# A change to a kernel

A Trainium2 kernel in Tile for eight cores. Each change is traced through the code before it is run; then its result is given, and at the end why.

## The inputs

From the reference program:

~~~python
D_MODEL = 1024
BATCH = 1
SEQ = 256
DEPTH = 2
D_MIX = D_MODEL
CONV_DIM = D_MIX // 4
CONV_K = 3
MLA_HEADS = 8
MLA_NOPE = 64
MLA_ROPE = 32
MLA_V = 64
MLA_Q_RANK = 384
MLA_KV_RANK = 256
LRU_DIM = D_MIX // 4
LRU_BLOCKS = 4
LRU_BW = LRU_DIM // LRU_BLOCKS
LRU_CONV_K = 4
LRU_C = 8.0
ROPE_THETA = 10000.0
Q_BLOCK = 128
D_FF = 3584
N_EXPERTS = 8
TOP_K = 2
N_DENSE = (DEPTH + 1) // 2
N_MOE = DEPTH // 2
DN_ALPHA = (2.0 * DEPTH) ** 0.25
DN_BETA = (8.0 * DEPTH) ** -0.25
LN_EPS = 1e-5
RMS_EPS = 1e-6
IN_SPLITS = (CONV_DIM, CONV_DIM, CONV_DIM, MLA_Q_RANK, MLA_KV_RANK, MLA_ROPE, LRU_DIM, LRU_DIM)
D_IN = sum(IN_SPLITS)
MIX_SPLITS = (CONV_DIM, MLA_HEADS * MLA_V, LRU_DIM)
kernel_name = "hymba_style_conv_mla_rglru_moe_encoder"
~~~

The reference program's inputs, by name, type and shape, before any split over the cores:

~~~text
x: bfloat16 [1, 256, 1024]
ln_in_g: bfloat16 [1024]
ln_in_b: bfloat16 [1024]
w_in: bfloat16 [2, 1024, 1952]
conv_w: bfloat16 [2, 3, 256]
q_norm_g: bfloat16 [2, 384]
w_uq: bfloat16 [2, 384, 768]
kv_norm_g: bfloat16 [2, 256]
w_ukv: bfloat16 [2, 256, 1024]
lru_conv_w: bfloat16 [2, 4, 256]
lru_conv_b: bfloat16 [2, 256]
lru_wa: bfloat16 [2, 2, 4, 64, 64]
lru_ba: bfloat16 [2, 2, 256]
lru_wi: bfloat16 [2, 2, 4, 64, 64]
lru_bi: bfloat16 [2, 2, 256]
lru_lam: bfloat16 [2, 2, 256]
mix_norm_g: bfloat16 [2, 1024]
w_out: bfloat16 [2, 1024, 1024]
ln1_g: bfloat16 [2, 1024]
ln1_b: bfloat16 [2, 1024]
dense_w_gate: bfloat16 [1, 1024, 3584]
dense_w_up: bfloat16 [1, 1024, 3584]
dense_w_down: bfloat16 [1, 3584, 1024]
moe_w_router: bfloat16 [1, 1024, 8]
moe_w_gate: bfloat16 [1, 8, 1024, 3584]
moe_w_up: bfloat16 [1, 8, 1024, 3584]
moe_w_down: bfloat16 [1, 8, 3584, 1024]
ln2_g: bfloat16 [2, 1024]
ln2_b: bfloat16 [2, 1024]
~~~

## The kernel

This version passes the check below. Parts that the changes do not touch are left out, as marked.

~~~python
import ml_dtypes
import numpy as np
from concourse import bass, mybir
F32 = mybir.dt.float32
F16 = mybir.dt.float16
BF16 = mybir.dt.bfloat16
I32 = mybir.dt.int32
ALU = mybir.AluOpType
AF = mybir.ActivationFunctionType
AX = mybir.AxisListType
GROUPS = [list(range(8))]
ALL8 = ("core_a", "core_b", "hbm")
ALPHA = float((2.0 * 2) ** 0.25)
SCALE = float(96 ** -0.5)
def input_shard_spec():
    return {
        "x": (None, ALL8, None),
        "conv_w": (None, None, ALL8),
        "w_uq": (None, None, ALL8),
        "w_ukv": (None, None, ALL8),
        "lru_wa": (None, None, ("core_a", "core_b"), None, "hbm"),
        "lru_wi": (None, None, ("core_a", "core_b"), None, "hbm"),
# ... lines 23 to 48 left out
def kernel(tc, ins, outs):
    nc = tc.nc
    V, S, G, T, Q = nc.vector, nc.scalar, nc.gpsimd, nc.tensor, nc.sync
    out = outs[0]
    cnp, hnp, bnp = _consts()
    cdr = nc.inline_tensor(cnp, "k_const_f32")
    hdr = nc.inline_tensor(hnp, "k_const_f16")
    bdr = nc.inline_tensor(bnp, "k_const_bf16")
    pid, gpid = Q.partition_id(), G.partition_id()
    own32 = pid * 32
    oth32 = (pid // 2) * 64 + (32 - (pid % 2) * 32)
    def sync_dep(a, b):
        tc.add_manual_dep(
            a.ins, b.ins.name,
            mybir.DependencyInfo(mybir.DependencyClass.Sync, mybir.DependencyReason.DATA),
            reason="pacing",
        )
    from contextlib import ExitStack
    with ExitStack() as es:
        wp = es.enter_context(tc.sbuf_pool(name="wp", bufs=1))
        cp = es.enter_context(tc.sbuf_pool(name="cp", bufs=1))
        bk = es.enter_context(tc.sbuf_pool(name="bk", bufs=1))
        pp = es.enter_context(tc.psum_pool(name="pp", bufs=7))
        pw = es.enter_context(tc.psum_pool(name="pw", bufs=1))
        def ps(dt=F32, n=512):
            return pp.tile([128, n], dt, name="psb", tag="psb")
        mxs = ExitStack()
        wk = mxs.enter_context(tc.sbuf_pool(name="mx", bufs=1))
        def r128(ap):
            return ap.rearrange("(k c) -> k c", c=128)
        xin = cp.tile([32, 1024], BF16, name="xin")
        Q.dma_start(out=xin[:], in_=ins["x"][0])
        identb = cp.tile([128, 128], BF16, name="identb")
        Q.dma_start(out=identb[:], in_=bdr[:, :])
        cones = cp.tile([128, 128], F32, name="cones")
        V.memset(cones[:], 1.0 / 1024)
        pr0 = cp.tile([16, 128], BF16, name="pr0")
        S.dma_start(out=pr0[0:8, :], in_=r128(ins["ln_in_g"][:]))
        S.dma_start(out=pr0[8:16, :], in_=r128(ins["ln_in_b"][:]))
        identh = cp.tile([128, 128], F16, name="identh")
        ones1 = cp.tile([128, 128], F32, name="ones1")
        it16 = cp.tile([128, 256], F16, name="it16")
        iota, tri16 = it16[:, 0:128], it16[:, 128:256]
        rope = wk.tile([128, 512], F32, name="rope")
        ropeo = wk.tile([64, 32], F32, name="ropeo")
        pr = cp.tile([128, 128], BF16, name="pr", tag="pr")
        pr2 = cp.tile([48, 128], BF16, name="pr2")
        epsb = cp.tile([128, 3], F32, name="epsb")
        for i, v in enumerate((1e-5, 1e-6, 1e-18)):
            V.memset(epsb[:, i:i + 1], v)
        V.memset(rope[0:64, 0:256], SCALE)
        V.memset(pr[:], 0.0)
        V.memset(pr2[:], 0.0)
        state = {"gate": None}
        def gate(*insts):
            state["gate"] = insts
        def ld(out_ap, in_ap, q=None):
            d = (q or Q).dma_start(out=out_ap, in_=in_ap)
            for g_ in state["gate"] or ():
                sync_dep(d, g_)
            return d
        W = [dict() for _ in range(2)]
        def load_lat(l, parts=(0, 1)):
            win = ins["w_in"][l].rearrange("(k p) c -> p k c", p=128)
            W[l].setdefault("lat", [])
            for i in parts:
                t = wp.tile([128, 4, 704], BF16, name="lat%d_%d" % (l, i), tag="D%d" % (3 + i))
                ld(t[:, :, 0:672], win[:, 4 * i:4 * i + 4, 768:1440], Q)
                W[l]["lat"].append(t)
        def swap_rope(l):
            for t in W[l]["lat"]:
                for i in (G.tensor_copy(t[:, :, 672:688], t[:, :, 656:672]), G.tensor_copy(t[:, :, 688:704], t[:, :, 640:656])):
                    if l:
                        sync_dep(i, state["ln"])
        def load_mixer(l, mid=None):
            w = W[l]
            win = ins["w_in"][l].rearrange("(k p) c -> p k c", p=128)
            z = w["z"] = wk.tile([128, 8, 224], BF16, name="z%d" % l)
            uq_ = w["uq"] = wk.tile([128, 3, 128], BF16, name="uq%d" % l)
            w["ukv"] = wk.tile([128, 2, 128], BF16, name="ukv%d" % l)
            hb = ((pid if l else gpid) % 2) * 32
            def small():
                for nm in ("lru_wa", "lru_wi"):
                    t = wk.tile([96, 2, 32], BF16, name=nm + str(l))
                    w[nm] = t
                    G.memset(t[:], 0.0)
                    src = ins[nm][l, :, 0].rearrange("d r c -> r d c")
                    for r, o in ((0, hb), (64, 32 - hb)):
                        d = ld(t[r:r + 32], src[bass.ds(o, 32)], None if l else G)
                        if not l:
                            sync_dep(d, state["ln"])
                        yield
            w["small"] = small()
            for j, o in ((4, own32 + 1696), (6, oth32 + 1696), (0, own32), (1, own32 + 256), (2, own32 + 512), (3, own32 + 1440)):
                if j == 1 and mid:
                    mid()
                ld(z[:, :, 32 * j:32 * j + 32], win[:, :, bass.ds(o, 32)])
                if j == 0 and mid:
                    for _ in w["small"]:
                        pass
            ld(uq_[:, :, 0:96], ins["w_uq"][l].rearrange("(k p) c -> p k c", p=128))
            ld(w["ukv"][:], ins["w_ukv"][l].rearrange("(k p) c -> p k c", p=128))
            G.tensor_copy(z[:, :, 160:192], z[:, :, 128:160])
            G.tensor_copy(uq_[:, :, 96:112], uq_[:, :, 80:96])
            G.tensor_copy(uq_[:, :, 112:128], uq_[:, :, 64:80])
        def load_wout(l, halves=(0, 1), mid=None):
            wo = ins["w_out"][l]
            W[l].setdefault("out", [])
            for i in halves:
                t = wp.tile([128, 4, 1024], BF16, name="wout%d_%d" % (l, i), tag="D%d" % (5 + i))
                W[l]["out"].append(t)
                if i == 0 and mid:
                    mid(t)
                    continue
                sm_ = W[l]["small"]
                ld(t[0:64], wo[256 + 256 * i:512 + 256 * i].rearrange("(r p) d -> p r d", p=64))
                next(sm_, None)
                next(sm_, None)
                ld(t[64:96], wo[128 * i:128 * i + 128].rearrange("(r p) d -> p r d", p=32))
                next(sm_, None)
                ld(t[96:128], wo[768 + 128 * i:896 + 128 * i].rearrange("(r p) d -> p r d", p=32))
                next(sm_, None)
        load_lat(0)
        swap_rope(0)
        Q.dma_start(out=rope[64:96, :], in_=cdr[64:96, 0:512])
        for j, o in ((0, own32), (2, oth32)):
            lcw_ = ins["lru_conv_w"][:, :, :].rearrange("l k c -> (l k) c")
            Q.dma_start(out=pr2[0:8, 32 * j:32 * j + 32], in_=lcw_[:, bass.ds(o, 32)])
            Q.dma_start(out=pr2[8:10, 32 * j:32 * j + 32], in_=ins["lru_conv_b"][:, bass.ds(o, 32)])
        Q.dma_start(out=ropeo[:], in_=cdr[0:64, bass.ds(own32, 32)])
        for j, nm in enumerate(("lru_ba", "lru_bi", "lru_lam")):
            G.dma_start(out=pr2[10 + 2 * j:12 + 2 * j, 0:64], in_=ins[nm][:, :, :].rearrange("l d c -> l (d c)"))
        G.dma_start(out=pr2[16:22, 64:96], in_=ins["conv_w"][:, :, :].rearrange("l k c -> (l k) c"))
        G.dma_start(out=pr2[32:38, :], in_=ins["q_norm_g"][:, :].rearrange("l (k c) -> (l k) c", c=128))
        G.dma_start(out=pr2[38:42, :], in_=ins["kv_norm_g"][:, :].rearrange("l (k c) -> (l k) c", c=128))
        def late_params():
            for i, nm in enumerate(("ln1_g", "ln1_b", "ln2_g", "ln2_b")):
                ld(pr[16 + 16 * i:32 + 16 * i, :], ins[nm][:, :].rearrange("l (k c) -> (l k) c", c=128))
                yield
            for l in range(2):
                mg = ins["mix_norm_g"][l]
                rows = pr[90 + 8 * l:98 + 8 * l, :]
                ld(rows[:, 0:64], mg[256:768].rearrange("(r c) -> r c", c=64))
                yield
                ld(rows[:, 64:96], mg[0:256].rearrange("(r c) -> r c", c=32))
                yield
                ld(rows[:, 96:128], mg[768:1024].rearrange("(r c) -> r c", c=32))
                yield
        def transpose_params(after):
            pt_ps = ps(BF16, 1024)
            t = T.transpose(pt_ps[0:128, 0:128], pr[:], identb[:])
            order(t, after)
            V.tensor_copy(pt[:], pt_ps[:, 0:128])
            return t
        wr = cp.tile([128, 8, 8], BF16, name="wr")
        gmask16 = cp.tile([128, 128], BF16, name="gmask16")
        G.tensor_copy(identh[:], identb[:])
        G.memset(gmask16[:], 0.0)
        for a, b, n in ((0, 64, 512), (64, 96, 256), (96, 128, 256)):
            G.memset(gmask16[a:b, a:b], 1.0 / n)
        qmask = cp.tile([128, 128], F32, name="qmask")
        gb4 = wk.tile([4, 2, 2, 128], BF16, name="gb4")
        sel = wk.tile([4, 32, 4], BF16, name="sel")
        gbq = cp.tile([128, 2, 256], BF16, name="gbq")
        gq, bq = gbq[:, 0], gbq[:, 1]
        gsrc = ins["moe_w_gate"][0, 0].rearrange("(k p) c -> p k c", p=128)
        usrc = ins["moe_w_up"][0, 0].rearrange("(k p) c -> p k c", p=128)
        dsrc = ins["moe_w_down"][0, 0].rearrange("(j p) c -> p j c", p=128)
        dgu = wp.tile([128, 8, 896], BF16, name="dgu", tag="D0")
        dd = wp.tile([128, 4, 1024], BF16, name="dd", tag="D2")
        V.memset(dd[64:128, 3], 0.0)
        mg_t, mu_t = {}, {}
        def load_ff(which, j, pool=None):
            ts, src, nm = ((mg_t, gsrc, "mg"), (mu_t, usrc, "mu"))[which]
            t = (pool or wp).tile([128, 8, 512], BF16, name="%s%d" % (nm, j))
            ts[j] = t
            for hf in range(2):
                ld(t[:, 4 * hf:4 * hf + 4, :], src[:, 4 * hf:4 * hf + 4, 512 * j:512 * j + 512])
        pt = cp.tile([128, 128], F32, name="pt")
        pt2 = cp.tile([128, 48], F32, name="pt2")
        pin = cp.tile([128, 16], F32, name="pin")
        x0 = wk.tile([128, 8, 32], F32, name="x0", tag="uu")
        dgc = wk.tile([96, 4, 96], F16, name="dgc")
        dgs = wk.tile([96, 3, 32], F16, name="dgs")
        def load_x0():
            xp_ = ps(BF16, 1024)
            for k in range(8):
                xi = T.transpose(xp_[:, 32 * k:32 * k + 32], xin[:, 128 * k:128 * k + 128], identb[0:32, 0:32])
            warm(3, xi)
            V.tensor_copy(x0[:].rearrange("p k t -> p (k t)"), xp_[:, 0:256])
        def load_pin(after, mm):
            pp_ = ps(BF16, 1024)
            t = T.transpose(pp_[:, 0:16], pr0[:], identb[0:16, 0:16])
            order(t, mm)
            order(S.copy(pin[:], pp_[:, 0:16]), after)
            return t
        def params(mm, dve):
            order(V.tensor_copy(pr2[0:10, 32:64], pr2[0:10, 0:32]), dve)
            pt_ps = ps(BF16, 1024)
            order(T.transpose(pt_ps[0:128, 0:48], pr2[:], identb[0:48, 0:48]), mm)
            V.tensor_copy(pt2[:], pt_ps[:, 0:48])
            build_taps(0, V)
        def build_taps(l, eng):
            for e, t, r, n, o, m in ((G, dgc, slice(0, 96), 4, 4 * l, 96), (eng, dgs, slice(64, 96), 3, 16 + 3 * l, 32)):
                e.tensor_tensor(t[r], identb[r, r].unsqueeze(1).to_broadcast([m, n, m]), pt2[r, o:o + n].unsqueeze(2).to_broadcast([m, n, m]), ALU.mult)
        LN_EPS, RMS_EPS, TINY = (epsb[:, i:i + 1] for i in range(3))
        table = {"ins": None}
        wps = pw.tile([128, 512], F32, name="wps")
        def warm(n, after=None):
            for _ in range(n):
                m = T.matmul(wps[:], identb[:], identb[:].unsqueeze(1).to_broadcast([128, 4, 128]), start=True, stop=True)
                if after is not None:
                    order(m, after)
                after = m
            return after
        def order(a, b):
            tc.add_manual_dep(
                a.ins, b.ins.name,
                mybir.DependencyInfo(mybir.DependencyClass.NoSync, mybir.DependencyReason.DATA),
                reason="activation table order",
            )
        def use_table(name, after=()):
            p = S.preload_act_table_set(name)
            for a in after:
                order(p, a)
            if table["ins"] is not None:
                order(p, table["ins"])
            table["ins"] = p
        def act(*a, **k):
            i = S.activation(*a, **k)
            if table["ins"] is not None:
                order(i, table["ins"])
            return i
        def power(dst, src, eps, p, scale=1.0):
            act(dst, src, AF.Ln, bias=eps, scale=scale)
            return act(dst, dst, AF.Exp, scale=p)
        LNT, TANHT = "natural_log_exp_and_others", "exp_and_others"
        use_table(LNT)
        ones_d = cones[:]
        V.memset(ones1[:], 1.0)
        cosT, sinT = rope[0:96, 0:256], rope[64:96, 256:512]
        coso, sino = ropeo[0:32, :], ropeo[32:64, :]
        sp = cp.tile([64, 8], F32, name="sp")
        def decay_rates():
            lam = pt2[0:64, 14:16]
            nl, e, w1, d1, ln, mk = (cp.tile([64, 2], F32, name="sp%d" % i) for i in range(6))
            S.activation(nl[:], lam, AF.Abs)
            act(e[:], nl[:], AF.Exp, scale=-1.0)
            V.tensor_scalar(out=w1[:], in0=e[:], scalar1=1.0, scalar2=None, op0=ALU.add)
            last = act(ln[:], w1[:], AF.Ln)
            def rest(after):
                order(V.tensor_scalar(out=d1[:], in0=w1[:], scalar1=1.0, scalar2=None, op0=ALU.subtract), after)
                V.tensor_scalar(out=mk[:], in0=d1[:], scalar1=0.0, scalar2=None, op0=ALU.is_equal)
                order(V.tensor_add(ln[:], ln[:], mk[:]), after)
                V.tensor_add(d1[:], d1[:], mk[:])
                V.reciprocal(d1[:], d1[:])
                V.tensor_mul(ln[:], ln[:], d1[:])
                V.tensor_mul(ln[:], ln[:], e[:])
                order(V.tensor_scalar(out=nl[:], in0=lam, scalar1=-1.0, scalar2=0.0, op0=ALU.mult, op1=ALU.max), after)
                V.tensor_add(ln[:], ln[:], nl[:])
                V.tensor_scalar(out=sp[:, 0:2], in0=ln[:], scalar1=2.0, scalar2=None, op0=ALU.mult)
                V.tensor_scalar(out=sp[:, 6:8], in0=ln[:], scalar1=-4.0, scalar2=None, op0=ALU.mult)
                order(V.tensor_scalar(out=sp[:, 2:6], in0=pt2[0:64, 10:14], scalar1=0.5, scalar2=None, op0=ALU.mult), after)
            state["rest"] = rest
            return last
        xall = cp.tile([128, 2, 8, 128], F16, name="xall", tag="ex0")
        def xk(k):
            return xall[:, k // 4, :, 32 * (k % 4):32 * (k % 4) + 32]
        yall = wk.tile([128, 8, 32], F16, name="yall")
        def xchg(dst, src, stream, **kw):
            with tc.collective(replica_groups=GROUPS, shared_outs=[dst[:]], sems=1, stream=stream) as cc:
                inc = cc.remote_dma_broadcast_einops(dst[:], src[:], remote_sem=cc.sems[0], **kw)
                cc.wait_inc(cc.sems[0], inc, acquire=[dst[:]])
        def xchg_list(items, stream):
            with tc.collective(replica_groups=GROUPS, shared_outs=[d[:] for d, _, _ in items], sems=len(items), stream=stream) as cc:
                incs = [cc.remote_dma_broadcast_einops(d, s_, remote_sem=sem, **kw) for (d, s_, kw), sem in zip(items, cc.sems)]
                for (d, _, _), inc, sem in zip(items, incs, cc.sems):
                    cc.wait_inc(sem, inc, acquire=[d[:]])
        def xchg2(dsts, srcs, stream, **kw):
            xchg_list([(d, s_, kw) for d, s_ in zip(dsts, srcs)], stream)
        def bc(ap, shape, axis):
            return ap.unsqueeze(axis).to_broadcast(shape)
        HALVES = (slice(0, 4), slice(4, 8))
        def layer_norm(r, g, b, nm, make=None, then=None, planes=None, mid=None, hot=0, router=False, split=False):
            st = bk.tile([128, 2, 2, 33], F32, name="ln_st")
            if router:
                V.memset(st[:, :, :, 32:33], 0.0)
            sq = bk.tile([128, 8, 32], F32, name="ln_sq")
            p_ = ps()
            n = 33 if router else 32
            if router:
                state["rp"] = rp = ps()
            parts = HALVES if make else (slice(0, 8),)
            for h, ks in enumerate(parts):
                if make:
                    make(h)
                sqi = S.activation(sq[:, ks], r[:, ks], AF.Square)
                V.tensor_reduce(out=st[:, h, 0, 0:32], in_=r[:, ks].rearrange("p k t -> p t k"), axis=AX.X, op=ALU.add)
                V.tensor_reduce(out=st[:, h, 1, 0:32], in_=sq[:, ks].rearrange("p k t -> p t k"), axis=AX.X, op=ALU.add)
            for h in range(len(parts)):
                if router:
                    for k in range(4 * h, 4 * h + 4):
                        T.matmul(rp[0:32, 0:8], r[:, k, :], wgc[:, k, :], start=(k == 0), stop=(k == 7))
                    if h:
                        for i in range(4):
                            T.matmul(p_[0:32, 33 * (i % 2) + 32:33 * (i % 2) + 33], st[:, i // 2, i % 2, 0:32], cones[:, 0:1], start=False, stop=False)
                si = T.matmul(p_[:, 0:2 * n], ones_d, st[:, h, :, 0:n], start=(h == 0), stop=(h == len(parts) - 1))
            if mid:
                si = mid(sqi, si)
            warm(hot, si)
            m2 = bk.tile([128, 2, 33], F32, name="ln_m2")
            S.activation(m2[:, 0, 0:n], p_[:, 0:n], AF.Square)
            V.tensor_tensor(m2[:, 1, 0:n], p_[:, n:2 * n], m2[:, 0, 0:n], ALU.subtract)
            rs = bk.tile([128, 33], F32, name="ln_rs")
            state["rs"] = rs
            last = power(rs[:, 0:n], m2[:, 1, 0:n], LN_EPS, -0.5)
            if then:
                use_table(then, [last])
            c = bk.tile([128, 8, 32], F32, name="ln_c")
            sh, shh = [128, 8, 32], [128, 4, 32]
            V.tensor_tensor(c[:], r[:], bc(p_[:, 0:32], sh, 1), ALU.subtract)
            V.tensor_tensor(c[:], c[:], bc(g, sh, 2), ALU.mult)
            xh = bk.tile([128, 8, 32], F16, name="xh", bufs=2)
            for ks in HALVES:
                V.tensor_tensor(c[:, ks], c[:, ks], bc(rs[:, 0:32], shh, 1), ALU.mult)
            for h, ks in enumerate(HALVES):
                state["ln"] = V.tensor_tensor(xh[:, ks], c[:, ks], bc(b[:, ks], shh, 2), ALU.add)
            if router:
                return None, xh
            if split:
                xchg2([xall[:, h] for h in range(2)], [xh[:, ks].rearrange("p k t -> p (k t)") for ks in HALVES], "x", repeat="R p f -> S p R f")
            else:
                xchg2([xall[:]], [xh[:].rearrange("p k t -> p (k t)")], "x", repeat="R p (h f) -> S p h R f", sizes=dict(h=2))
            xo = bk.tile([128, 8, 32], F32, name="x_" + nm, tag="xres", bufs=2)
            state["ln"] = V.tensor_tensor(xo[:], c[:], bc(b, sh, 2), ALU.add)
            return xo, xh
        def mixer(l, x, xh, after_x, after_l, after_y, pre=None):
            w = W[l]
            gate(state["ln"])
            after_x()
            planes = (xh,)
            if l == 0:
                xl = wk.tile([128, 8, 32], F16, name="xl")
# ... lines 392 to 405 left out
            st = wk.tile([128, 2, 32], F32, name="lat_st")
            sq = wk.tile([128, 5, 32], F32, name="lat_sq", tag="uu")
# ... lines 408 to 416 left out
            rs = wk.tile([128, 2, 32], F32, name="lat_rs")
            last = [power(rs[:].rearrange("p a t -> p (a t)"), p_[:, 0:64], RMS_EPS, -0.5)]
            if pre:
                last.append(pre())
            use_table(TANHT, last)
            ln_ = wk.tile([128, 168], F32, name="lat_n", tag="rt")
            lw = wk.tile([128, 168], F16, name="lw%d" % l, tag="lw")
# ... lines 424 to 429 left out
            kr = wk.tile([32, 2, 32], F32, name="kr")
# ... lines 431 to 436 left out
            lall = [wk.tile([128, 8, 168], F16, name="lh%d" % l, tag="lh")]
            srcs = [lw]
            if l == 0:
                V.tensor_copy(lw[:], ln_[:])
                lo = wk.tile([128, 168], F16, name="lo")
                lwi = V.tensor_sub(lo[:], ln_[:], lw[:])
                lall.append(wk.tile([128, 8, 168], F16, name="ll"))
                srcs.append(lo)
                state["rest"](lwi)
            xchg2([t[:] for t in lall], [t[:] for t in srcs], "l", repeat="R p f -> S p R f")
            gate(lwi)
            after_l()
            lv = [t[:, :, 0:160].rearrange("p r (b t) -> p r b t", b=5) for t in lall]
# ... lines 450 to 454 left out
            Y = wk.tile([128, 256], F16, name="Y")
            t1, t2, t3, t5, t6 = (wk.tile([128, 256], F32, name="mt%d" % i) for i in range(5))
            A = wk.tile([96, 260], F16, name="A")
            xp = wk.tile([96, 260], F16, name="xp")
# ... lines 459 to 467 left out
            xc16 = wk.tile([96, 256], F16, name="xc16")
# ... lines 469 to 481 left out
            uu = wk.tile([64, 256], F32, name="uu", tag="uu")
# ... lines 483 to 506 left out
                    T.matmul(kq[:, q], identh[:, rows], lall[pl][:, :, 160:168], start=(q == 0 and pl == 0), stop=(q == 3 and pl == npl - 1))
            for dst, rows, c0, c1 in ((qps, slice(0, 96), 0, 96), (sws, slice(64, 96), 96, 128)):
                n = 0
                for v in lv:
                    for k in range(3):
                        T.matmul(dst[rows, 0:256], w["uq"][:, k, c0:c1], v[:, :, k, :], start=(n == 0), stop=(n == 3 * npl - 1))
                        n += 1
            kvc = wk.tile([128, 2, 8, 32], F16, name="kvc")
            for k in range(2):
                G.tensor_copy(kvc[:, k], lv[0][:, :, 3 + k, :])
            for tb in range(2):
                for k in range(2):
                    vi = T.matmul(vps[:, 64 * tb:64 * tb + 64], kvc[:, k, 4 * tb:4 * tb + 4, :].rearrange("p r t -> p (r t)"), w["ukv"][:, k, 64:128], start=(k == 0), stop=(k == 1))
            Kt = wk.tile([96, 256], F32, name="Kt", tag="Kt")
            Qt = wk.tile([96, 256], F32, name="Qt")
            rt = wk.tile([96, 256], F32, name="rt", tag="rt")
            V.tensor_copy(Kt[:], kps[0:96, 0:256])
            use_table(LNT, th)
            power(sq2, sv, TINY[0:64], 0.5, scale=1.0 / 16)
            qti = V.tensor_tensor(Qt[:], qps[0:96, 0:256], cosT, ALU.mult)
            rti = V.tensor_tensor(rt[64:96], sws[64:96, 0:256], sinT, ALU.mult)
            qadd = V.tensor_add(Qt[64:96], Qt[64:96], rt[64:96])
            if l:
                order(late[0], qadd)
            else:
                order(late[0], qti)
                order(rti, late[0])
            vs = wk.tile([128, 2, 64], F16, name="vs")
            S.copy(vs[:].rearrange("p a d -> p (a d)"), vps[:, 0:128])
            order(V.tensor_mul(uu[:], uu[:], sq2), qadd)
            h0, h1 = t5[96:128, 0:256], t6[96:128, 0:256]
            order(gli, late[0])
            scan = V.tensor_tensor_scan(h0, aa[0:32, :], uu[0:32, :], 0.0, ALU.mult, ALU.add)
            mx = wk.tile([128, 2], F32, name="mx")
            sm = wk.tile([128, 2], F32, name="sm")
            dgm = wk.tile([128, 2, 128], F16, name="dgm")
            P = [wk.tile([128, 256], F16, name="P%d" % b) for b in range(2)]
            warm(2, vi)
            scs = [ps() for _ in range(2)]
            for b in range(2):
                si = T.matmul(scs[b][:, 0:256], Qt[:, 128 * b:128 * b + 128], Kt[:], start=True, stop=True)
                mxi = V.tensor_reduce(out=mx[:, b:b + 1], in_=scs[b][:, 0:256], axis=AX.X, op=ALU.max, negate=True)
                if l:
                    order(scan, mxi)
                else:
                    order(mxi, scan)
                act(P[b][:], scs[b][:, 0:256], AF.Exp, bias=mx[:, b:b + 1], accum_out=sm[:, b:b + 1])
            warm(6, si)
            scan2 = V.tensor_tensor_scan(h1[:, ::-1], aa[32:64, ::-1], uu[32:64, ::-1], 0.0, ALU.mult, ALU.add)
            order(scan2, mxi)
            for b in range(2):
                ri = V.reciprocal(sm[:, b:b + 1], sm[:, b:b + 1])
                order(ri, scan if l else scan2)
                dgi = V.tensor_scalar(out=dgm[:, b], in0=identh[:], scalar1=sm[:, b:b + 1], scalar2=None, op0=ALU.mult)
            if l:
                order(scan2, dgi)
            else:
                order(gli, dgi)
            E = V if l else G
            E.tensor_tensor(h0, h0, h1, ALU.add)
            yl = E.tensor_tensor(Y[96:128, :], h0, gl[96:128, :], ALU.mult)
            PT = [wk.tile([128, 256], F16, name="PT%d" % b) for b in range(2)]
            yp = ps()
            for kb in range(2):
                ptp = ps()
                for b in range(2):
                    T.matmul(ptp[:, 128 * b:128 * b + 128], P[b][:, 128 * kb:128 * kb + 128], dgm[:, b], start=True, stop=True)
                if kb or l:
                    S.copy(PT[kb][:], ptp[:, 0:256])
                else:
                    V.tensor_copy(PT[kb][:], ptp[:, 0:256])
            for kb in range(2):
                ypj = ypi = T.matmul(yp[0:64, 0:256], vs[:, kb], PT[kb][:], start=(kb == 0), stop=(kb == 1))
            yi = V.tensor_copy(Y[0:64, :], yp[0:64, 0:256])
            if l == 0:
                ypi = transpose_params(ypi)
            warm(8 if l else 6, ypi)
            xchg(yall, Y, "y", rearrange="R p (S t) -> S p R t")
            ysq = wk.tile([128, 8, 32], BF16, name="ysq", tag="rt")
            yg = wk.tile([128, 8, 32], F32, name="yg", tag="Kt")
            S.activation(ysq[:], yall[:], AF.Square)
            gate(ypj)
            after_y()
            G.tensor_tensor(yg[:], yall[:], bc(pt[:, 90 + 8 * l:98 + 8 * l], [128, 8, 32], 2), ALU.mult)
            p_ = ps()
            for r in range(8):
                yqi = T.matmul(p_[:, 0:32], gmask16[:], ysq[:, r], start=(r == 0), stop=(r == 7))
            warm(5, yqi)
            yv = wk.tile([128, 32], F32, name="yv")
            power(yv[:], p_[:, 0:32], RMS_EPS, -0.5)
            yn = wk.tile([128, 8, 32], F16, name="yn")
            V.tensor_tensor(yn[:], yg[:], bc(yv[:], [128, 8, 32], 1), ALU.mult)
            op = [ps() for _ in range(2)]
            for b in range(8):
                for r in range(8):
                    oi = T.matmul(op[b // 4][:, 32 * (b % 4):32 * (b % 4) + 32], w["out"][r // 4][:, r % 4, 128 * b:128 * b + 128], yn[:, r, :], start=(r == 0), stop=(r == 7))
            warm(2, oi)
            res = bk.tile([128, 8, 32], F32, name="res")
            def make(h):
                V.scalar_tensor_tensor(out=res[:, HALVES[h]].rearrange("p k t -> p (k t)"), in0=x[:, HALVES[h]].rearrange("p k t -> p (k t)"), scalar=ALPHA, in1=op[h][:, 0:128], op0=ALU.mult, op1=ALU.add)
            return layer_norm(res, pt[:, 16 + 8 * l:24 + 8 * l], pt[:, 32 + 8 * l:40 + 8 * l], "a%d" % l, make, then=TANHT, hot=6 if l else 12, router=bool(l), split=True)
        fall = [cp.tile([128, 8, 128], F16, name="fall%d" % i, tag="ex1%d" % i) for i in range(2)]
        def scatter(pt16):
            xchg2([f[:].rearrange("p r (b t) -> p r b t", b=4) for f in fall], [pt16[:, ks] for ks in HALVES], "f", rearrange="R p b (S t) -> S p R b t")
        def silu_mul(dst, g, u, tmp):
            i = act(tmp, g, AF.Tanh, scale=0.5)
            V.scalar_tensor_tensor(out=tmp, in0=tmp, scalar=1.0, in1=g, op0=ALU.add, op1=ALU.mult)
            V.scalar_tensor_tensor(out=dst, in0=tmp, scalar=0.5, in1=u, op0=ALU.mult, op1=ALU.mult)
            return i
        md = {}
        def load_down(i, a=0, b=4):
            if i == 0 and i not in md:
                t = wp.tile([128, 2, 4, 1024], BF16, name="md01", tag="D0")
                md[0], md[1] = t[:, 0], t[:, 1]
            if i not in md:
                md[i] = wp.tile([128, 4, 1024], BF16, name="md%d" % i, tag="D%d" % i)
            for h in range(a, b, 2):
                e = min(h + 2, b)
                ld(md[i][:, h:e], dsrc[:, 4 * i + h:4 * i + e, :])
        load_x0()
        x, xh = layer_norm(x0, pin[:, 0:8], pin[:, 8:16], "in", planes=1, mid=load_pin, hot=6)
        half = []
        wo0 = ins["w_out"][0]
        def after_gate():
            gate(state["ln"])
            load_wout(0, (0,), half.append)
            ld(half[0][64:96], wo0[0:128].rearrange("(r p) d -> p r d", p=32))
        load_mixer(0, after_gate)
        units = [(ts, src, nm, j, k) for j in range(5) for ts, src, nm in ((mg_t, gsrc, "mg"), (mu_t, usrc, "mu")) for k in range(8)]
        def load_next(n):
            n = int(2 * n)
            while n and units:
                ts, src, nm, j, k = units[0]
                if k == 0:
                    ts[j] = wp.tile([128, 8, 512], BF16, name="%s%d" % (nm, j))
                m = min(2, n, 8 - k)
                ld(ts[j][:, k:k + m, :], src[:, k:k + m, 512 * j:512 * j + 512])
                del units[:m]
                n -= m
        def seg0x():
            load_next(1.5)
        def seg0l():
            small = late_params()
            def some(n):
                for _ in range(n):
                    next(small, None)
            ld(half[0][96:128], wo0[768:896].rearrange("(r p) d -> p r d", p=32))
            ld(dgu[:, :, 0:448], ins["dense_w_gate"][0].rearrange("(k p) c -> p k c", p=128))
            some(4)
            ld(half[0][0:64], wo0[256:512].rearrange("(r p) d -> p r d", p=64))
            some(2)
            t = wp.tile([128, 4, 1024], BF16, name="wout0_1", tag="D6")
            W[0]["out"].append(t)
            ld(t[0:64], wo0[512:768].rearrange("(r p) d -> p r d", p=64))
            some(2)
            some(1)
            ld(t[64:96], wo0[128:256].rearrange("(r p) d -> p r d", p=32))
            some(1)
            ld(t[96:128], wo0[896:1024].rearrange("(r p) d -> p r d", p=32))
            some(1)
            load_next(1.5)
        def seg0y():
            ld(dgu[:, :, 448:896], ins["dense_w_up"][0].rearrange("(k p) c -> p k c", p=128))
            ld(dd[:, 0:3], ins["dense_w_down"][0][0:384].rearrange("(k p) c -> p k c", p=128))
            ld(dd[0:64, 3], ins["dense_w_down"][0][384:448])
            load_lat(1, (0,))
            load_next(0.5)
        def segE():
            ld(wr[:], ins["moe_w_router"][0].rearrange("(k p) e -> p k e", p=128))
            load_lat(1, (1,))
            swap_rope(1)
            load_mixer(1)
            load_wout(1, (0,))
            load_next(3)
            for i, nm in enumerate(("ln2_g", "ln2_b")):
                ld(gb4[:, i], ins[nm][1].rearrange("(f q c) -> q f c", f=2, q=4))
        def segF():
            load_wout(1, (1,))
            load_next(3)
            ld(it16[:], hdr[:, :])
            ld(qmask[:], cdr[:, 512:640])
        def seg1x():
            load_next(3)
        def seg1l():
            load_next(13)
        wrf, wgc = (bk.tile([128, 8, 8], F32, name=n) for n in ("wrf", "wgc"))
        s2, rsum = (bk.tile([128, 16], F32, name=n) for n in ("s2", "rsum"))
        sh88 = [128, 8, 8]
        def router_weights():
            rw = ps()
            T.matmul(rw[:, 0:16], ones1[:], rsum[:], start=True, stop=True)
            S.copy(s2[:], rw[:, 0:16])
            G.tensor_tensor(wgc[:], wgc[:], bc(s2[:, 0:8], sh88, 1), ALU.subtract)
        def seg1y():
            load_next(13)
        x, xh = mixer(0, x, xh, seg0x, seg0l, seg0y, decay_rates)
        gate(state["ln"])
        segE()
        build_taps(1, G)
        G.tensor_tensor(wgc[:], wr[:], bc(pt[:, 24:32], sh88, 2), ALU.mult)
        G.tensor_tensor(wrf[:], wr[:], bc(pt[:, 40:48], sh88, 2), ALU.mult)
        V.tensor_reduce(out=rsum[:, 0:8], in_=wgc[:].rearrange("p k e -> p e k"), axis=AX.X, op=ALU.add)
        V.tensor_scalar(out=rsum[:, 0:8], in0=rsum[:, 0:8], scalar1=1.0 / 1024, scalar2=None, op0=ALU.mult)
        V.tensor_reduce(out=rsum[:, 8:16], in_=wrf[:].rearrange("p k e -> p e k"), axis=AX.X, op=ALU.add)
        hT = bk.tile([128, 4, 256], F16, name="hT", tag="xt")
        G.memset(hT[64:128, 3], 0.0)
        gub = [ps() for _ in range(4)]
        blk = {}
        tmps = [wk.tile([128, 256], F32, name="ft%d" % c, tag=t) for c, t in enumerate(("Kt", "rt", "Qt", "Y"))]
        def ff_up(b, *js):
            for i, j in enumerate(js):
                blk[j] = gub[b][:, 256 * i:256 * i + 256]
            for ks in (range(4), range(4, 8)):
                for i, j in enumerate(js):
                    for k in ks:
                        T.matmul(blk[j], dgu[:, k, 128 * j:128 * j + 128], xk(k), start=(k == 0 and i == 0), stop=(k == 7 and i == len(js) - 1))
        def ff_silu(c):
            m = 128 if c < 3 else 64
            i = act(tmps[c][0:m], blk[c][0:m], AF.Tanh, scale=0.5)
            V.scalar_tensor_tensor(out=tmps[c][0:m], in0=tmps[c][0:m], scalar=1.0, in1=blk[c][0:m], op0=ALU.add, op1=ALU.mult)
            return i
        def ff_mul(q):
            r = slice(64 * (q % 2), 64 * (q % 2) + 64)
            ur = slice(64 - 64 * (q % 2), 128 - 64 * (q % 2))
            V.scalar_tensor_tensor(out=hT[r, q // 2], in0=tmps[q // 2][r], scalar=0.5, in1=blk[(q + 7) // 2][ur], op0=ALU.mult, op1=ALU.mult)
        ff_up(0, 0, 3)
        last = ff_silu(0)
        ff_mul(0)
        last = ff_silu(3)
        for c in (1, 2):
            ff_up(c, c, 3 + c)
            last = ff_silu(c)
            ff_mul(2 * c - 1)
            ff_mul(2 * c)
        ff_up(3, 6)
        ff_mul(5)
        ff_mul(6)
        use_table(LNT, [last])
        router_weights()
        part = bk.tile([128, 8, 256], F16, name="part")
        dps = [ps() for _ in range(4)]
        fi = []
        def ff_down(b, c):
            o = 256 * (b % 2)
            return T.matmul(dps[b // 2][:, o:o + 256], dd[:, c, 128 * b:128 * b + 128], hT[:, c], start=(c == 0 and b % 2 == 0), stop=(c == 3 and b % 2 == 1))
        for c in range(2):
            for b in range(8):
                ff_down(b, c)
        for b2 in range(4):
            for i in range(2):
                ff_down(2 * b2 + i, 2)
                di = ff_down(2 * b2 + i, 3)
            for i in range(2):
                fi_ = (V.tensor_copy if i else S.copy)(part[:, 2 * b2 + i], dps[b2][:, 256 * i:256 * i + 256])
                fi.append(fi_)
        scatter(part)
        warm(6, di)
        gate(*fi)
        segF()
        fsum = [ps() for _ in range(2)]
        res = bk.tile([128, 8, 32], F32, name="res")
        for h in range(2):
            for r in range(8):
                if h and not r:
                    warm(2, fs)
                fs = T.matmul(fsum[h][:, 0:128], identh[:], fall[h][:, r, :], start=(r == 0), stop=(r == 7))
        V.tensor_copy(sel[:], identb[0:4, 0:4].unsqueeze(1).to_broadcast([4, 32, 4]))
        gbp = ps()
        gbi = T.matmul(gbp[:], sel[:].rearrange("p t q -> p (t q)"), gb4[:].rearrange("p i f c -> p (i f c)"), start=True, stop=True)
        order(gbi, fs)
        S.copy(gbq[:].rearrange("p i c -> p (i c)"), gbp[:])
        warm(2, gbi)
        def make(h):
            V.scalar_tensor_tensor(out=res[:, HALVES[h]].rearrange("p k t -> p (k t)"), in0=x[:, HALVES[h]].rearrange("p k t -> p (k t)"), scalar=ALPHA, in1=fsum[h][:, 0:128], op0=ALU.mult, op1=ALU.add)
        x, xh = layer_norm(res, pt[:, 48:56], pt[:, 64:72], "b0", make, hot=6)
        x, xh = mixer(1, x, xh, seg1x, seg1l, seg1y)
        mxs.close()
        wk = lk = es.enter_context(tc.sbuf_pool(name="lk", bufs=1, reuse_waits="tile"))
        lg = wk.tile([32, 8], F32, name="lg")
        V.scalar_tensor_tensor(out=lg[:], in0=state["rp"][0:32, 0:8], scalar=state["rs"][0:32, 32:33], in1=s2[0:32, 8:16], op0=ALU.mult, op1=ALU.add)
        tp = [ps(F16, 1024) for _ in range(2)]
        for k in range(8):
            ti_ = T.transpose(tp[k // 4][0:32, 128 * (k % 4):128 * (k % 4) + 128], xh[:, k, :], identh[:])
        warm(7, ti_)
        xt = bk.tile([32, 1024], F16, name="xt", tag="xt")
        x1i = S.copy(xt[:, 0:512], tp[0][0:32, 0:512])
        m8 = wk.tile([32, 8], F32, name="m8")
        V.max(m8[:], lg[:])
        nm1 = wk.tile([32, 2], F32, name="nm1")
        nmi = V.tensor_scalar(out=nm1[:, 0:1], in0=m8[:, 0:1], scalar1=-1.0, scalar2=None, op0=ALU.mult)
        ee = wk.tile([32, 16], F32, name="ee")
        x2i = V.tensor_copy(xt[:, 512:1024], tp[1][0:32, 0:512])
        order(x2i, nmi)
        order(x1i, act(ee[:, 0:8], lg[:], AF.Exp, bias=nm1[:, 0:1]))
        gates = wk.tile([32, 8], F32, name="gates")
        eei = V.scalar_tensor_tensor(out=ee[:, 8:16], in0=lg[:], scalar=m8[:, 1:2], in1=ee[:, 0:8], op0=ALU.is_ge, op1=ALU.mult, accum_out=nm1[:, 1:2])
        order(eei, x2i)
        V.reciprocal(nm1[:, 1:2], nm1[:, 1:2])
        gi = V.tensor_scalar(out=gates[:], in0=ee[:, 8:16], scalar1=nm1[:, 1:2], scalar2=None, op0=ALU.mult)
        C = cp.tile([128, 2], F32, name="C")
        ones16 = cp.tile([128, 128], F16, name="ones16", tag="pr")
        V.memset(ones16[:], 1.0)
        xg = cp.tile([128, 2, 2, 512], F16, name="xg", tag="ex0")
        xchg_list([(C[:], gates[:], dict(rearrange="R (a h) S -> S (R a) h", sizes=dict(h=2)))] + [
            (xg[:, i], xt[:, 512 * i:512 * i + 512], dict(repeat="R (a h) c -> S (R a) h c", sizes=dict(h=2))) for i in range(2)], "l")
        gate(gi, x1i)
        xq = cp.tile([128, 256], F16, name="xq")
        load_next(40)
        for j in (5, 6):
            load_ff(0, j, lk)
# ... lines 817 to 824 left out
        M = wk.tile([128, 2], F32, name="M")
        M16 = wk.tile([128, 2], F16, name="M16")
# ... lines 827 to 831 left out
        slot = wk.tile([128, 8], F32, name="slot")
        V.tensor_copy(slot[:, 4:8], sp_[:, 0:4])
        cnt = wk.tile([128, 1], I32, name="cnt")
# ... lines 835 to 840 left out
        pout = bk.tile([128, 2, 2, 512], F16, name="pout", tag="part")
        s01 = wk.tile([128, 2, 128], F16, name="s01")
        sg = wk.tile([128, 2, 128], F16, name="sg")
        xe = wk.tile([128, 8, 128], F16, name="xe")
        GT = wk.tile([128, 2, 128], F16, name="GT")
# ... lines 846 to 862 left out
        fe = bk.tile([128, 1024], F16, name="fe", tag="xt")
        def add_rows(o, d):
            S.copy(fe[:, o:o + 512], d[:])
            for h in range(2):
                dp = ps()
                T.matmul(dp[:], GT[:, h], fe[:, o:o + 512], start=True, stop=True)
                dst = pout[:, o // 512, h, :]
                V.tensor_add(dst, dst, dp[:])
        hts = [cp.tile([128, 8, 128], F16, name="hta%d" % i, tag="ex1%d" % i) for i in range(2)]
        hts += [wk.tile([128, 8, 128], F16, name="htb"), wk.tile([128, 4, 128], F16, name="htc")]
        def experts(n):
            for j2 in range(14):
# ... lines 875 to 880 left out
                tmp = bk.tile([128, 256], F32, name="ftmp", tag="ftmp", bufs=2)
# ... lines 882 to 885 left out
            dt_ = [bk.tile([128, 4, 128], F16, name="dt%d" % i, tag=t) for i, t in enumerate(("ln_sq", "ln_c"))]
            def down(i, b, js=range(4)):
                for j in (4 * i + a for a in js):
                    T.matmul(acc[b // 2][:, 128 * (b % 2):128 * (b % 2) + n], md[i][:, j % 4, 128 * b:128 * b + 128], hts[j // 8][:, j % 8, 0:n], start=(j == 0 and b % 2 == 0), stop=(j == 27 and b % 2 == 1))
            def to_rows(g):
                tps = ps(F16, 1024)
                for b in (2 * g, 2 * g + 1):
                    T.transpose(tps[0:n, 128 * (b % 2):128 * (b % 2) + 128], dt_[g // 2][:, b % 4, 0:n], identh[:])
                (V.tensor_copy if g % 2 else S.copy)(fe[0:n, 256 * g:256 * g + 256], tps[0:n, 0:256])
            def to_tokens(g):
                for h in range(2):
                    dp = ps()
                    T.matmul(dp[:, 0:256], GT[0:n, h], fe[0:n, 256 * g:256 * g + 256], start=True, stop=True)
                    (V.tensor_copy if h else S.copy)(pout[:, g // 2, h, 256 * (g % 2):256 * (g % 2) + 256], dp[:, 0:256])
# ... lines 900 to 913 left out
        def overflow():
            route(2)
            d0, d1 = ps(), ps()
            hs = bk.tile([128, 512], F16, name="hs", tag="ln_sq")
            hT2 = bk.tile([128, 4, 128], F16, name="hT2", tag="ln_c")
            for j in range(7):
# ... lines 920 to 923 left out
                for hf in range(2):
                    tmp = bk.tile([128, 256], F32, name="ftmp", tag="ftmp", bufs=2)
# ... lines 926 to 949 left out
        fall = [cp.tile([128, 8, 128], F16, name="fin%d" % i, tag="ex1%d" % i) for i in range(2)]
        xchg2([t[:] for t in fall], [pout[:, f] for f in range(2)], "f", rearrange="R (S a) h (q c) -> S (a h q) R c", sizes=dict(q=4))
        st2 = wk.tile([128, 10], F32, name="st2")
        use_table(LNT, [S.copy(st2[:, 8:9], pout[:, 0, 0, 0:1])])
        rq = bk.tile([128, 256], F32, name="res")
        sqq = bk.tile([128, 256], F32, name="ln_sq")
        mp = ps()
        cols = [slice(128 * f, 128 * f + 128) for f in range(2)]
        tot = bk.tile([128, 256], F32, name="tot", tag="ln_c")
        for f in range(2):
            u = bk.tile([128, 4, 32], F32, name="tot_u%d" % f)
# ... lines 961 to 974 left out
        yq = bk.tile([128, 256], F32, name="ln_c")
        order(V.scalar_tensor_tensor(out=yq[:], in0=rq[:], scalar=mean, in1=gq, op0=ALU.subtract, op1=ALU.mult), vi)
        power(rstd, nvar, LN_EPS, -0.5, scale=-1.0)
        ob = bk.tile([128, 256], BF16, name="ob", tag="xt")
        of = cp.tile([128, 2, 2, 512], BF16, name="of", tag="ex0")
# ... lines 980 to 985 left out
~~~

## The check

Each version is built for the chip and then run in the instruction-level simulator with its race detector on. The run must end, and the outputs must be finite and agree with the reference within bounds. A version can fail by a data race, a semaphore race, a deadlock, NaN or inf, wrong values, a read of memory that it has not written, or a refusal by the build. The simulator fills memory that was never written with NaN and refuses most reads of bytes that still belong to an earlier tile. Tile gives a tile its slot at its first write; tiles of one tag take their slots in the order in which the code first writes them, while other ready work may be reordered; a deadlock over slots is found when the kernel is built.

## Change 1, to the kernel above

~~~diff
--- before.py
+++ after.py
@@ -171,6 +171,10 @@
         load_lat(0)
         swap_rope(0)
         Q.dma_start(out=rope[64:96, :], in_=cdr[64:96, 0:512])
+        half = []
+        wo0 = ins["w_out"][0]
+        load_wout(0, (0,), half.append)
+        ld(half[0][64:96], wo0[0:128].rearrange("(r p) d -> p r d", p=32))
         for j, o in ((0, own32), (2, oth32)):
             lcw_ = ins["lru_conv_w"][:, :, :].rearrange("l k c -> (l k) c")
             Q.dma_start(out=pr2[0:8, 32 * j:32 * j + 32], in_=lcw_[:, bass.ds(o, 32)])
@@ -625,13 +629,7 @@
                 ld(md[i][:, h:e], dsrc[:, 4 * i + h:4 * i + e, :])
         load_x0()
         x, xh = layer_norm(x0, pin[:, 0:8], pin[:, 8:16], "in", planes=1, mid=load_pin, hot=6)
-        half = []
-        wo0 = ins["w_out"][0]
-        def after_gate():
-            gate(state["ln"])
-            load_wout(0, (0,), half.append)
-            ld(half[0][64:96], wo0[0:128].rearrange("(r p) d -> p r d", p=32))
-        load_mixer(0, after_gate)
+        load_mixer(0, lambda: gate(state["ln"]))
         units = [(ts, src, nm, j, k) for j in range(5) for ts, src, nm in ((mg_t, gsrc, "mg"), (mu_t, usrc, "mu")) for k in range(8)]
         def load_next(n):
             n = int(2 * n)
@@ -651,19 +649,17 @@
                 for _ in range(n):
                     next(small, None)
             ld(half[0][96:128], wo0[768:896].rearrange("(r p) d -> p r d", p=32))
+            ld(half[0][32:64], wo0[256:512].rearrange("(r p) d -> p r d", p=64)[32:64])
             ld(dgu[:, :, 0:448], ins["dense_w_gate"][0].rearrange("(k p) c -> p k c", p=128))
-            some(4)
-            ld(half[0][0:64], wo0[256:512].rearrange("(r p) d -> p r d", p=64))
             some(2)
             t = wp.tile([128, 4, 1024], BF16, name="wout0_1", tag="D6")
             W[0]["out"].append(t)
             ld(t[0:64], wo0[512:768].rearrange("(r p) d -> p r d", p=64))
+            some(3)
+            ld(t[64:96], wo0[128:256].rearrange("(r p) d -> p r d", p=32))
+            some(3)
+            ld(t[96:128], wo0[896:1024].rearrange("(r p) d -> p r d", p=32))
             some(2)
-            some(1)
-            ld(t[64:96], wo0[128:256].rearrange("(r p) d -> p r d", p=32))
-            some(1)
-            ld(t[96:128], wo0[896:1024].rearrange("(r p) d -> p r d", p=32))
-            some(1)
             load_next(1.5)
         def seg0y():
             ld(dgu[:, :, 448:896], ins["dense_w_up"][0].rearrange("(k p) c -> p k c", p=128))
@@ -682,7 +678,7 @@
                 ld(gb4[:, i], ins[nm][1].rearrange("(f q c) -> q f c", f=2, q=4))
         def segF():
             load_wout(1, (1,))
-            load_next(3)
+            load_next(2)
             ld(it16[:], hdr[:, :])
             ld(qmask[:], cdr[:, 512:640])
         def seg1x():
~~~

### Trace

1. The hunks in order:
   - Hunk 1: after the `rope[64:96, :]` load, the code now creates `half`, `wo0` and the tile `wout0_0` (pool `wp`, tag `D5`, [128, 4, 1024] BF16), and loads its partitions 64:96.
   - Hunk 2: the old `half`, `wo0` and `after_gate` go; `load_mixer(0, ...)` gets a lambda that only sets the gate.
   - Hunk 3: in `seg0l`, a load of `half[0][32:64]` is added and the load of `half[0][0:64]` is removed. The `some(...)` counts move and change.
   - Hunk 4: in `segF`, `load_next(3)` becomes `load_next(2)`.

2. Hunk 1, names. Is everything defined at the new place? `load_wout`, `ld`, `W`, `wp` and `ins` are all defined above `load_lat(0)`. `load_wout(0, (0,), half.append)` runs one trip with i = 0: it makes the tile with tag `"D%d" % (5 + i)` = `D5`, appends it to `W[0]["out"]`, calls `mid(t)`, and takes `continue`. The line `sm_ = W[l]["small"]` comes after that `continue`, so the missing `W[0]["small"]` is never looked up. `half[0]` is then the tile. The names hold.

3. Hunk 1, gate and queue. `ld` loops over `state["gate"] or ()`, and `state` starts as `{"gate": None}`, so the early load of 64:96 gets no pacing edge. It reads an input tensor and writes a fresh tile, so it needs no producer. The operand is `wo0[0:128]` viewed with p=32, giving [32, 4, 1024], equal to `half[0][64:96]`. The early start costs only queue time.

4. Hunk 1, slot. Could the earlier first write upset tag `D5`? The printed users are `wout0_0`, then `wout1_0` in `segE`, then `md5` through `load_down`. `load_lat` uses `D3` and `D4`, `dgu` uses `D0` and `dd` uses `D2`. So `wout0_0` is still the first writer of `D5`, and nothing must be released for it. The pool size is unchanged, since the tile and its tag existed already.

5. Hunk 2. In `load_mixer`, `mid()` is called at `j == 1`, after the loads for j = 4, 6 and 0. At j = 0, `mid` is truthy, so `for _ in w["small"]` exhausts the generator as it did. The lambda then runs `gate(state["ln"])`; `state["ln"]` was set by the preceding `layer_norm`, whose last assignment is the `xo` add. Later `ld` calls wait on it. `mixer` sets the same kind of gate before `after_x()`. No wait is lost for data: the gates carry the reason "pacing", and Tile tracks tile dependencies itself.

6. Hunk 3, the counts. `late_params` yields once in each of four trips, then three times for each of two layers: 4 + 6 = 10 loads. Before, the calls were 4, 2, 2, 1, 1, 1 = 11, with one call spare because of `next(small, None)`. Now they are 2, 3, 3, 2 = 10. Does the tenth load still get issued? Each `next` runs up to a yield that follows its load: the first call issues `ln1_g`, the fifth the first `mix_norm_g` rows, the tenth `rows[:, 96:128]` for l = 1. Ten calls issue all ten, so `pr` rows 16:80 and 90:106 are filled before `transpose_params`.

7. Hunk 3, partitions of `wout0_1`. The three loads remain: 0:64 from `wo0[512:768]`, 64:96 from `wo0[128:256]`, 96:128 from `wo0[896:1024]`. All 128 partitions are covered.

8. Hunk 3, partitions of `wout0_0`. The writes now are:
   - 64:96, in hunk 1;
   - 96:128, by `ld(half[0][96:128], wo0[768:896]...)`;
   - 32:64, by `ld(half[0][32:64], wo0[256:512].rearrange("(r p) d -> p r d", p=64)[32:64])`, a DRAM view of [32, 4, 1024] that matches its target.

   Who writes 0:32? The old line `ld(half[0][0:64], ...)` covered it and is gone. Hunk 1 adds a load for 64:96 only. `load_wout` skips its own loads for this half by `continue`. Among printed lines, no other one refers to `half[0]`; `W[0]["out"]` is otherwise only read. So partitions 0:32, all 4 blocks of 1024 BF16, or 8 KiB per partition, stay unwritten.

9. Is that part read? In `mixer(0, ...)` the output projection is `T.matmul(op[b // 4][...], w["out"][r // 4][:, r % 4, 128 * b:128 * b + 128], yn[:, r, :], ...)`. For b = 0, r = 0 the stationary operand is `wout0_0[:, 0, 0:128]`, all 128 partitions. The trips r = 0 to 3 read this tile for each b from 0 to 7; r = 4 to 7 read `wout0_1`. As the Trainium skill's TensorE page has it, the product is `lhsT.T @ rhs`, contracting over the partitions, so rows 0:32 enter every output element. There is no mask on the read.

10. Could old contents make it finite? `D5` has no earlier tile, by step 4, so these bytes were never written by the kernel in any way. The simulator holds NaN there. Ordering cannot help: there is no write to order. The first matmul of the projection meets them on every schedule. The tile itself is otherwise written, so Tile gives it a slot and the build has no cause in the printed lines to stop on space or deadlock.

11. Hunk 4. `units` has 5 · 2 · 8 = 80 entries. The calls take 3, 3, 1, 6, then 4 instead of 6, then 6, 26, 26: 75 against 77. `load_next(40)` later asks for 80 and drains the remaining 5. Entry 75 is j = 4, `mu`, k = 3, whose tile exists since entry 72, so `ts[j]` is present. The bound `m = min(2, n, 8 - k)` never crosses a tile. All expert weights still arrive.

12. Weighing. Hunks 1, 2 and 4 only move or pace loads, and the `some` counts come out at exactly ten. The fault is in hunk 3: partitions 0:32 of `wout0_0` lost their load, and the layer-0 output projection reads them. It is certain on every schedule and first met at b = 0, r = 0. NaN would spread from the same read, but the read of unwritten memory itself comes first. Left-out parts of `mixer` are unchanged by the diff, and nothing printed suggests a write there. The forecast is a failure by a read of memory never written.

Verdict before the run: it reads memory that it has not written, or goes out of bounds (chance of passing: 3 in 100).

### Result

The version read memory that it had not written, or went out of bounds.

~~~text
concourse.bass_interp.WorkerFailure: Worker process crashed during simulation: 1 (exit code 1), 2 (exit code 1), 3 (exit code 1), 4 (exit code 1), 5 (exit code 1), 6 (exit code 1), 8 (exit code 1)
Worker 1 raised RuntimeError: Attempt to read data for sbuf tensor wout0_0_148 (id: 20) accessed memory that's partially uninitialized
(The other workers' errors are in this exception's `raised`, and on stderr.)
~~~

## Trying a fix

Step 8 found this fault: the message's `wout0_0_148` is the tile `wout0_0`, partly uninitialized because partitions 0:32 lost their load, which step 9 shows the projection reading. The repair must load those rows too; widening the added `half[0][32:64]` load to 0:64 does so.

~~~diff
--- before.py
+++ after.py
@@ -650,5 +650,5 @@
                     next(small, None)
             ld(half[0][96:128], wo0[768:896].rearrange("(r p) d -> p r d", p=32))
-            ld(half[0][32:64], wo0[256:512].rearrange("(r p) d -> p r d", p=64)[32:64])
+            ld(half[0][0:64], wo0[256:512].rearrange("(r p) d -> p r d", p=64))
             ld(dgu[:, :, 0:448], ins["dense_w_gate"][0].rearrange("(k p) c -> p k c", p=128))
             some(2)
~~~

The three loads of `wout0_0` now cover 64:96, 96:128 and 0:64, so every row the projection reads is written, with the row mapping of the passing kernel. The tile, tag and slot stay the same, and no space is added. The remaining risk is a second fault behind the first: the earlier first write on `D5`, the moved parameter loads, or the `load_next(2)` pacing. Steps 4, 6 and 11 hold on these, so a pass is likely. Chance of passing: 93 in 100.

The patched version passed the check.

The run confirms that, with 0:64 written, the unwritten read is gone and nothing hid behind it; the patched version was not run on a chip. The patch cures the fault. It gives up only the narrower 32:64 load; the early 64:96 load, the place of the widened load in `seg0l` before the `dgu` load, and the new counts stay. `wout0_1` already has all its rows, so no printed place needs the same mend. No hunk was tested alone.

## Why change 1 failed

The rule that decides the case is the check's own: a version fails by "a read of memory that it has not written". Before the change, `ld(half[0][0:64], ...)` together with the loads of 64:96 and 96:128 met it for `wout0_0`. A chip would be harmed too, though not run: the matmul computes `lhsT.T @ rhs`, as the Trainium skill's TensorE page states, so whatever lay in those 32 rows would enter the sum in place of weights.

The trace in hindsight. Step 8 decided it by listing the partition ranges of `wout0_0`, and step 9 tied the gap to a read of all 128 partitions; both hold. The counts of steps 6 and 11 agree with a recount: ten `next` calls for ten loads, and 75 units against 77, with the last 5 drained by `load_next(40)`. The result settles that the build accepts the kernel and that the unwritten read is reported before any NaN in an output. The patched version keeps the early 64:96 load, the new `some` counts and `load_next(2)`, so together those changes pass the check. That no left-out line writes partitions 0:32, which steps 8 and 12 could only presume from the printed lines, is borne out by the message and the repair.

To carry over. When the loads of one tile are split or moved to new places, list the ranges still written, in partitions and along each row, and check that together they cover everything that any instruction reads from the tile.
